# A change to a kernel

A Trainium2 kernel in raw Bass for eight cores. Each change is traced through the code before it is run; then its result is given, and at the end why.

## The inputs

From the reference program:

~~~python
D_MODEL = 1024
BATCH = 8
SEQ = 2048
DEPTH = 2
N_MIXERS = 2
HEAD_DIM = 64
HEADS_PER_GROUP = 5
DIL_WINDOWS = (128, 512, 2048)
DIL_RATES = (1, 4, 16)
N_GROUPS = len(DIL_RATES)
N_ATTN_HEADS = N_GROUPS * HEADS_PER_GROUP
ATTN_WIDTH = N_ATTN_HEADS * HEAD_DIM
BLOCK = 64
ROPE_THETA = 10000.0
CONV_WIDTH = 3
D_FF = 4 * D_MODEL
EPS = 1e-6
NEG_INF = -1e30
kernel_name = "hybrid_dilated_attn_shortconv_encoder"
def setup_inputs(seed: int = 0) -> dict:
    key = jax.random.key(seed)
    ks = jax.random.split(key, 20)
    f32 = jnp.float32
    def dense(k, fi, fo):
        return jax.random.normal(k, (fi, fo), f32) * fi ** -0.5
    def gain(k, n):
        return 1.0 + 0.02 * jax.random.normal(k, (n,), f32)
    return {
        "x": jax.random.normal(ks[0], (BATCH, SEQ, D_MODEL), f32),
        "l0_norm_mix": gain(ks[1], D_MODEL),
        "l0_w_qkv": dense(ks[2], D_MODEL, 3 * ATTN_WIDTH),
        "l0_q_norm": gain(ks[3], HEAD_DIM),
        "l0_k_norm": gain(ks[4], HEAD_DIM),
        "l0_w_o": dense(ks[5], ATTN_WIDTH, D_MODEL),
        "l0_norm_mlp": gain(ks[6], D_MODEL),
        "l0_w_up": dense(ks[7], D_MODEL, D_FF),
        "l0_w_down": dense(ks[8], D_FF, D_MODEL),
        "l1_norm_mix": gain(ks[9], D_MODEL),
        "l1_w_in": dense(ks[10], D_MODEL, 3 * D_MODEL),
        "l1_conv_w": jax.random.normal(ks[11], (CONV_WIDTH, D_MODEL), f32) * CONV_WIDTH ** -0.5,
        "l1_w_out": dense(ks[12], D_MODEL, D_MODEL),
        "l1_norm_mlp": gain(ks[13], D_MODEL),
        "l1_w_up": dense(ks[14], D_MODEL, D_FF),
        "l1_w_down": dense(ks[15], D_FF, D_MODEL),
        "final_norm": gain(ks[16], D_MODEL),
    }
~~~

## The kernel

This version passes the check below. Parts that the changes do not touch are left out, as marked.

~~~python
from contextlib import ExitStack
import numpy as np
import concourse.bass as bass
import concourse.mybir as mybir
from concourse.bass_utils import run_bass_kernel_spmd
F32 = mybir.dt.float32
BF16 = mybir.dt.bfloat16
AF = mybir.ActivationFunctionType
ALU = mybir.AluOpType
T = 2048
EPS = 1e-6
DILS = (1, 4, 16)
C_ON, C_O1, C_SEL, C_MB, C_M16, NCST = 0, 128, 256, 512, 1280, 1408
S_GN, S_GQ, S_CW, S_EPS, NSM = 0, 40, 44, 68, 70
U_HT, U_X, U_W, U_OT, U_V, U_DT, U_C = 0, 16384, 49152, 65536, 81920, 97280, 101376
U_SM = U_C + NCST
U_NB = U_SM + 192
U_RS = U_NB + 2048
U_END = 106416
A_E = U_W + 10752
A_B = (A_E + 12288, A_E + 16384, A_E + 20480, A_E + 36864)
H_E = A_E + 24576
CELL = 64
UNITS = [(0, 0), (1, 0), (2, 0), (2, 1), (1, 1), (0, 1)]
PMU = 5
FILL = 'v11 v10 p1 v20 v21 p2 p3 p4 p5 p6 p7'.split()
AHEAD = [0, 0, 0, 1, 1, 0, 0, 4]
PRI_P = [-1100, 300, 900, 3300, 4300, 4650, 6300, 6650]
PRI_R = [-150, 300, 1300, 2300, 3300, 4300, 6300, 6300]
PRI_V = [0, 800, 1310]
PRI_F = [5600, 7900]
PEB = [7]
PS_BASE = 1 << 20
class _Op:
    __slots__ = ("sbuf", "alts", "eng", "fn", "cost", "chan", "fill", "nbytes", "deps", "idx", "pri",
                 "pos", "sig", "sig_idx", "succ", "nwait", "ready", "start", "done", "waits")
class Prog:
    ENGS = ("pe", "act", "dve", "pool", "sp")
    def __init__(self):
        self.ops = []
        self.writer = {}
        self.readers = {}
        self.pri = 0.0
    @staticmethod
    def cells(rngs):
        for (half, lo, hi) in rngs:
            step = CELL if lo < PS_BASE else 1
            a, b = lo // step, (hi - 1) // step
            for h in ((0, 1) if half == 2 else (half,)):
                for c in range(a, b + 1):
                    yield (h, c) if lo < PS_BASE else (h + 4, c)
    def op(self, eng, fn, reads, writes, cost, chan=None, fill=None, nbytes=0):
        o = _Op()
        o.alts = eng if isinstance(eng, list) else [(eng, fn, cost)]
        o.eng, o.fn, o.cost = o.alts[0]
        o.chan, o.fill, o.nbytes = chan, fill, nbytes
        o.idx = len(self.ops)
        o.pri = self.pri
        o.sig = False
        deps = set()
        pe = o.eng == "pe"
        o.sbuf = all(r[1] < PS_BASE for r in reads)
        rc = list(self.cells(reads))
        wc = list(self.cells(writes))
        for c in rc:
            w = self.writer.get(c)
            if w is not None:
                deps.add(w)
            if c[0] >= 4 and not pe:
                deps.update(self.readers.get(c, ()))
        for c in wc:
            w = self.writer.get(c)
            if w is not None:
                deps.add(w)
            deps.update(self.readers.get(c, ()))
        for c in rc:
            self.readers.setdefault(c, set()).add(o)
        for c in wc:
            self.writer[c] = o
            self.readers[c] = set()
        deps.discard(o)
        if chan is not None:
            same = [d for d in deps if d.chan == chan and d.fill == fill]
            for d in same:
                deps.discard(d)
                deps |= d.deps
        o.deps = deps
        self.ops.append(o)
        return o
    LAT_PE, LAT_X, DMA_BW = 0.45, 0.2, 225e3
    def schedule(self):
        for o in self.ops:
            o.succ = []
            o.nwait = len(o.deps)
            o.ready = 0.0
        for o in self.ops:
            for d in o.deps:
                d.succ.append(o)
        avail = {e: set() for e in self.ENGS}
        def release(o):
            for a in o.alts:
                avail[a[0]].add(o)
        for o in self.ops:
            if o.nwait == 0:
                release(o)
        free = {e: 0.0 for e in self.ENGS}
        both = {"dve": 0.0, "pool": 0.0}
        hist, h0, full = [], 0, True
        qfree = {"sp": 0.0, "pool": 0.0, "act": 0.0}
        order = []
        n = len(self.ops)
        while len(order) < n:
            best = None
            for e in self.ENGS:
                m = min((o.ready for o in avail[e]), default=None)
                if m is None:
                    continue
                t = max(free[e], m)
                if best is None or t < best[0]:
                    best = (t, e)
            t, e = best
            pick = None
            for o in avail[e]:
                if o.ready <= t and (pick is None or (o.pri, o.idx) < (pick.pri, pick.idx)):
                    pick = o
            o = pick
            for a in o.alts:
                avail[a[0]].discard(o)
                if a[0] == e:
                    alt = a
            o.eng, o.fn, o.cost = alt
            if o.sbuf and e in both and o.chan is None:
                left = max(0.0, both["pool" if e == "dve" else "dve"] - t)
                o.cost += min(0.75 * left, 3 * o.cost) if e == "dve" else 0.25 * min(o.cost, left)
                both[e] = t + o.cost
            if e == "pe":
                while h0 < len(hist) and hist[h0][1] < t - 4:
                    h0 += 1
                load = sum(min(b, t) - max(a, t - 4) for a, b in hist[h0:]) / 4
                if full and load < 0.5 and t > 25:
                    full = False
                elif load > 0.93:
                    full = True
                if not full:
                    o.cost *= 2
                hist.append((t, t + o.cost))
            free[e] = t + o.cost
            if o.chan is not None:
                other = "pool" if e == "sp" else "sp"
                s = max(t + o.cost + 1.2, qfree[e])
                dur = o.nbytes / self.DMA_BW
                qfree[e] = s + dur + min(dur, max(0.0, qfree[other] - s))
                o.done = qfree[e] + 1.2
            else:
                o.done = t + o.cost
            o.start = t
            order.append(o)
            for s in o.succ:
                lat = 0.0
                if o.chan is None:
# ... lines 161 to 164 left out
                s.ready = max(s.ready, o.done + lat)
                s.nwait -= 1
                if s.nwait == 0:
                    release(s)
        self.order = order
        self.est = max(o.done for o in order)
    def emit(self, nc, stack):
# ... lines 172 to 183 left out
        for o in self.order:
            k = know[o.eng]
            need = {}
            for d in o.deps:
# ... lines 188 to 195 left out
                elif v == need[key][0]:
                    need[key][1].append(d)
            o.waits = []
            items = sorted(need.items(), key=lambda kv: -max(d.done for d in kv[1][1]))
            for key, (v, ds) in items:
                if k.get(key, -1) >= v:
                    continue
                k[key] = v
                o.waits.append((key, v, ds[0]))
                if key[0] == "e":
                    ds[0].sig = True
# ... lines 207 to 218 left out
        for e in self.ENGS:
            sems[("e", e)] = stack.enter_context(nc.semaphore("s_" + e))
        for c in count:
            sems[("c", c)] = stack.enter_context(nc.semaphore("c_" + c))
        block = stack.enter_context(nc.Block())
        chan_eng = {o.chan: o.eng for o in self.order if o.chan is not None}
        def run_stream(ename, eng):
            for o in streams[ename]:
                for key, v, d in o.waits:
                    eng.wait_ge(sems[key], 16 * v if key[0] == "c" else d.sig_idx)
                inst = o.fn(eng)
                if o.chan is not None:
                    inst.then_inc(sems[("c", o.chan)], 16)
                elif o.sig:
                    inst.then_inc(sems[("e", ename)], 1)
            for c, n in count.items():
                if chan_eng[c] == ename and know[ename].get(("c", c), 0) < n:
                    eng.wait_ge(sems[("c", c)], 16 * n)
# ... lines 237 to 241 left out
class _Ring:
    def __init__(self, ids):
        self.ids = list(ids)
        self.i = 0
    def next(self):
        b = self.ids[self.i % len(self.ids)]
        self.i += 1
        return b
class Buf:
    def __init__(self, arena, off, n, f32=False):
        assert off % 2 == 0 and off + n <= U_END, (off, n)
        self.off, self.n, self.f32 = off, n, f32
        self.ap = arena[:, off:off + n]
        if f32:
            self.ap = self.ap.bitcast(F32)
    def r(self, lo=0, hi=None, half=2):
        k = 2 if self.f32 else 1
        return (half, self.off + k * lo, self.off + (self.n if hi is None else k * hi))
def build_nc():
    nc = bass.Bass("TRN2", target_bir_lowering=False)
    def din(name, shape):
        return nc.dram_tensor(name, list(shape), F32, kind="ExternalInput").ap()
# ... lines 264 to 277 left out
    scr_d = nc.dram_tensor("scr", [2, 2, 4096], BF16, kind="Internal").ap()
    out_d = nc.dram_tensor("outT", [1024, T], F32, kind="ExternalOutput").ap()
    xv = xT_d.rearrange("(c p) t -> p c t", p=128)
    ov = out_d.rearrange("(c p) t -> p c t", p=128)
    with ExitStack() as st:
        arena = st.enter_context(nc.sbuf_tensor("arena", [128, U_END], BF16))
        psum = st.enter_context(nc.psum_tensor("psum", [128, 4096], F32))
        def B(off, n, f32=False):
            return Buf(arena, off, n, f32)
        def PS(b, lo=0, hi=512, rows=slice(0, 128)):
            return psum[rows, b * 512 + lo:b * 512 + hi]
        def PR(b, half=2, nb=1):
            return (half, PS_BASE + b, PS_BASE + b + nb)
        p = Prog()
        def c_act(n, src_psum=True):
            return 0.16 + 0.00083 * n if src_psum else 0.18 + 0.00089 * n
        def c_dve(n, fast):
            return 0.15 + 0.00053 * n if fast else 0.16 + 0.00104 * n
        def MMS(mms, R, W, scale=1.0):
            cost = 0.0
            for m in mms:
                nn = 1
                for s in m[2].shape[1:]:
                    nn *= s
                cost += max(nn, 100) / 2400.0 + 0.0015
            mms = list(mms)
            def fn(e):
                for (o, l, r, s0, s1) in mms:
                    i = e.matmul(o, lhsT=l, rhs=r, start=s0, stop=s1, skip_group_check=True)
                return i
            return p.op("pe", fn, R, W, cost * scale)
        def ACT(out, in_, func, R, W, n, scale=None, bias=None, ps=True):
            kw = {}
            if scale is not None:
                kw["scale"] = scale
            if bias is not None:
                kw["bias"] = bias
            return p.op("act", lambda e: e.activation(out=out, in_=in_, func=func, **kw), R, W,
                        c_act(n, ps) + (0.09 if scale is not None and not isinstance(scale, float) else 0))
        def TT(eng, out, in0, in1, op, R, W, n, fast=False):
            cost = c_dve(n, fast) if eng == "dve" else 0.35 + 0.002 * n
            return p.op(eng, lambda e: e.tensor_tensor(out=out, in0=in0, in1=in1, op=op), R, W, cost)
        def STT(out, in0, scalar, in1, op0, op1, R, W, n):
            return p.op("dve", lambda e: e.scalar_tensor_tensor(out=out, in0=in0, scalar=scalar, in1=in1,
                                                                op0=op0, op1=op1), R, W, c_dve(n, False) + 0.06)
        def CP(out, in_, R, W, n, engs=("act", "dve"), more=0.0):
            alts = []
            for e_ in engs:
                if e_ == "act":
                    alts.append(("act", lambda e: e.copy(out=out, in_=in_), c_act(n) + more))
                else:
                    alts.append((e_, lambda e: e.tensor_copy(out=out, in_=in_), c_dve(n, False) + more))
            return p.op(alts, None, R, W, None)
        def DMA(eng, out, in_, R, W, chan, fill, nbytes):
            return p.op(eng, lambda e: e.dma_start(out=out, in_=in_), R, W,
                        1.3 if eng == "sp" else 1.0, chan=chan, fill=fill, nbytes=nbytes)
        fills = {}
        def nfill(chan):
            fills[chan] = fills.get(chan, -1) + 1
            return fills[chan]
# ... lines 338 to 356 left out
        X = [[B(o + 1024 * i, 1024, True) for (o, k) in pt for i in range(k)] for pt in xparts]
        Wq = [B(U_W + 2048 * i, 2048) for i in range(3)]
        Wv = [B(U_W + 8704 + 2560 * i, 2560) for i in range(3)]
        Pb = [B(U_NB, 1024), B(U_NB + 1024, 1024), B(U_W + 6144, 1024), B(U_W + 7168, 1024)]
        oT = [B(U_OT + 2048 * u, 2048) for u in range(8)]
        Vb = [B(U_V + 5120 * g, 5120) for g in range(3)]
        dtots = [B(U_DT, 4096, True), B(U_HT + 12288, 4096, True)]
        cosf = B(U_DT, 4096, True)
        sinf = B(U_V + 10240, 4096, True)
        slots = [B(U_W + 4096 * i, 4096) for i in range(4)]
        onesN = cst.ap[:, C_ON:C_ON + 128]
        ones1 = cst.ap[:, C_O1:C_O1 + 128]
        CR1, CRS, CRM = cst.r(0, C_SEL), cst.r(C_SEL, C_MB), cst.r(C_MB, NCST)
        eps_ap = sm.ap[:, S_EPS:S_EPS + 1]
        def h_ap(kc, lo, n):
            return hT.ap[:, kc * 2048 + lo:kc * 2048 + lo + n]
        def h_r(kc, lo, n):
            return hT.r(kc * 2048 + lo, kc * 2048 + lo + n)
        def h_all(lo, n):
            return [h_r(kc, lo, n) for kc in range(8)]
        def xs(tt, c, lo, n):
            b = X[tt][c]
            return b.ap[:, lo:lo + n], b.r(lo, lo + n)
        def load_w(buf, dview, kc, cols_, chan, after=None):
            o = buf.ap[:, 0:kc * cols_].rearrange("p (c f) -> p c f", c=kc)
            d = DMA("pool", o, dview.rearrange("(c p) f -> p c f", p=128), [], [buf.r(0, kc * cols_)],
                    chan, nfill(chan), 128 * kc * cols_ * 4)
            if after is not None:
                d.deps.add(after)
            return o
# ... lines 387 to 409 left out
        def sq_at(gidx, c, c0, n):
            if gidx < 4:
                return h_ap(c, c0, n), h_r(c, c0, n)
            lo = n * c + 4096 * (c0 // 512 % 2)
            return hT.ap[:, lo:lo + n], hT.r(lo, lo + n)
        def norm_tile(gidx, src, c0, n, bank, out_fn, pool=False, on_pe=True, after=0):
            if not on_pe:
                square_sum(gidx, src, c0, n, bank)
            for c in range(8 if on_pe else 0):
                xa, xr = src(c)
                o, r_ = sq_at(gidx, c, c0, n)
                alts = [("act", lambda e, o=o, i=xa: e.activation(out=o, in_=i, func=AF.Square), c_act(n, False)),
                        ("dve", lambda e, o=o, i=xa: e.tensor_tensor(out=o, in0=i, in1=i, op=ALU.mult),
                         c_dve(n, False))]
                if pool:
                    alts.append(("pool", alts[1][1], 0.2 + 0.0019 * n))
                p.op(alts, None, [xr], [r_], None)
                MMS([(PS(bank, 0, n), onesN, o, c == 0, c == 7)], [CR1, r_], [PR(bank)])
            nb_ = (nrt[gidx] if gidx else nrs)[ni[0] % 2]
            ni[0] += 1
            rs = nb_.ap[:, 0:n]
            ACT(rs, PS(bank, 0, n), AF.Ln, [PR(bank), sm.r()], [nb_.r(0, n)], n, bias=eps_ap)
            ACT(rs, rs, AF.Exp, [nb_.r(0, n)], [nb_.r(0, n)], n, scale=-0.5, ps=False)
            p.pri += after
            for c in (0, 1, 4, 5, 2, 3, 6, 7):
                out_fn(gidx, c, c0, n, src(c), nb_)
            p.pri -= after
        def norm_to_hT(gidx, c, c0, n, src, nb_):
            STT(h_ap(c, c0, n), src[0], sm.ap[:, S_GN + gidx * 8 + c:S_GN + gidx * 8 + c + 1],
                nb_.ap[:, 0:n], ALU.mult, ALU.mult, [src[1], sm.r(), nb_.r(0, n)], [h_r(c, c0, n)], n)
        wq_ap = {}
        wv_ap = {}
        def load_wq(u):
            if u < 7:
                wq_ap[u] = load_w(Wq[u % 3], wqk_d[u], 8, 256, "wq%d" % (u % 3))
            else:
                wq_ap[u] = load_w(Wq[u % 3], wqk7_d, 8, 128, "wq%d" % (u % 3))
        def load_wv(g):
            wv_ap[g] = load_w(Wv[g], wv_d[g], 8, 320, "wv%d" % g)
        def load_x_chunk(tt):
            xb = Xin[tt]
            for hf in range(2):
                o = arena[:, xb[0].off + hf * 4096:xb[0].off + (hf + 1) * 4096].bitcast(F32)
                DMA("pool", o.rearrange("p (c t) -> p c t", c=4), xv[:, 4 * hf:4 * hf + 4, tt * 512:(tt + 1) * 512],
                    [], [xb[c].r() for c in range(4 * hf, 4 * hf + 4)], "xi%d" % (2 * tt + hf), 0, 1 << 20)
        p.pri = -1000
# ... lines 456 to 472 left out
        pp = _Ring([0, 1])
        def proj(u, whichs, tt, ring=None):
            W = wq_ap[u]
            rw = raws[u % 2]
            bs = [(w, (ring or pp).next()) for w in whichs]
            for ks in ([(kc,) for kc in range(8)] if len(bs) > 1 else [range(8)]):
                MMS([(PS(b), W[:, kc, 128 * w:128 * w + 128], h_ap(kc, tt * 512, 512), kc == 0, kc == 7)
                     for w, b in bs for kc in ks],
                    [Wq[u % 3].r()] + [h_r(kc, tt * 512, 512) for kc in ks], [PR(b) for w, b in bs])
            for w, b in bs:
                lo = 2048 * w + tt * 512
                CP(rw.ap[:, lo:lo + 512], PS(b), [PR(b)], [rw.r(lo, lo + 512)], 512)
# ... lines 485 to 526 left out
        rope_end = {}
        def rope_b(u, which, dst, rows=None):
            c0, c1 = 2048 * which, 2048 * which + 2048
            cs = slice(c0, c1)
# ... lines 531 to 542 left out
        def key_tile(g, kt):
            D = DILS[g]
            nb = 16 // D
            t0 = (kt // nb) + D * 128 * (kt % nb)
            return lambda a: a[:, t0:t0 + 127 * D + 1:D] if D > 1 else a[:, t0:t0 + 128]
        def vproj(g, kt, ring=None):
            W = wv_ap[g]
            sel = key_tile(g, kt)
            b = (ring or pp).next()
            rr = h_all(kt * 128, 128) if g == 0 else h_all(512 * (kt % 4), 512) if g == 1 else [hT.r()]
            MMS([(PS(b, 0, 320), sel(h_ap(kc, 0, 2048)), W[:, kc, :], kc == 0, kc == 7) for kc in range(8)],
                [Wv[g].r()] + rr, [PR(b)])
            CP(Vb[g].ap[:, kt * 320:(kt + 1) * 320], PS(b, 0, 320), [PR(b)],
               [Vb[g].r(kt * 320, (kt + 1) * 320)], 320)
        pP = _Ring(range(4))
        pS = _Ring([2, 4])
        pO = (6, 7)
        def mask_ap(off, dims):
            base = cst.ap[:, off:off + 1]
            return bass.AP(tensor=base.tensor, offset=base.offset, ap=[list(base.ap[0])] + dims)
        def attention(u, g, lanes, first, dtot, rings):
            D = DILS[g]
            nl = len(lanes)
            ncol = 128 if D == 16 else 256
            per = (512 if nl == 2 else 1024) // ncol
            def hs(h):
                return slice(64 * h, 64 * h + 64)
            nb = 16 // D
            wq = min(256, 128 * nb)
            def qsel(kt):
                r, b = kt // nb, kt % nb
                q0 = min(max(128 * b - 64, 0), 128 * nb - wq)
                t0 = r + D * q0
                return q0, (lambda a: a[:, t0:t0 + (wq - 1) * D + 1:D] if D > 1 else a[:, t0:t0 + wq])
            def contrib(kt, q0):
                if D == 16:
                    return [(kt // 4, (kt % 4) * 128, 0, 128)]
                if D == 4:
                    return [(kt // 4, q0, 0, 256)]
                out = []
                for B_ in range(q0 // 512, (q0 + 255) // 512 + 1):
                    lo, hi = max(q0, 512 * B_), min(q0 + 256, 512 * B_ + 512)
                    out.append((B_, lo - 512 * B_, lo - q0, hi - lo))
                return out
            need = {}
            for kt in range(16):
                for (B_, _, _, _) in contrib(kt, qsel(kt)[0]):
                    need[B_] = kt
            bo, bd = rings[0]
            cur = [0, True]
            late = []
            def out_mms(P, parts):
                nonlocal bo, bd
                B_, new = cur
                fin = need[B_] == parts[-1][1]
                mms = []
                for q, (i, kt, oc0, pc0, nn) in enumerate(parts):
                    st0, st1 = new and q == 0, fin and q == len(parts) - 1
                    for kind in range(2):
                        for l, (h, slot, qb, kb) in enumerate(lanes):
                            col = (l * 512 if nl == 2 else 0) + i * ncol
                            pa = P.ap[:, col + pc0:col + pc0 + nn]
                            if kind == 0:
                                mms.append((PS(bo, oc0, oc0 + nn, rows=hs(h)),
                                            Vb[g].ap[:, kt * 320 + slot * 64:kt * 320 + slot * 64 + 64],
                                            pa, st0, st1))
                            elif nl == 2:
                                mms.append((PS(bd, oc0, oc0 + nn, rows=hs(h)), ones1[:, 0:64], pa, st0, st1))
                            else:
                                mms.append((PS(bd, oc0, oc0 + nn), ones1, pa, st0, st1))
                wr = [PR(bo), PR(bd)] if nl == 2 else [PR(bo, lanes[0][0]), PR(bd)]
                MMS(mms, [P.r(), CR1] + [Vb[g].r(kt * 320, (kt + 1) * 320) for (_, kt, _, _, _) in parts], wr, 0.8)
                cur[1] = False
                if fin:
                    evacuate(B_)
                    cur[:] = [B_ + 1, True]
                    bo, bd = rings[(B_ + 1) % len(rings)]
            def evacuate(B_):
                rng = (0, 2048)
                bv = lambda a: a
                if D == 16:
                    tv = lambda a: a.rearrange("p (j s) -> p j s", s=16)[:, :, 4 * B_:4 * B_ + 4]
                    bv = lambda a: a.rearrange("p (s j) -> p j s", s=4)
                elif D == 4:
                    tv = lambda a: a[:, B_:B_ + 511 * 4 + 1:4]
                else:
                    tv = lambda a: a[:, 512 * B_:512 * B_ + 512]
                    rng = (512 * B_, 512 * B_ + 512)
                rows, half = (slice(0, 128), 2) if nl == 2 else (hs(lanes[0][0]), lanes[0][0])
                more = 0.0 if D == 1 else 0.7
                CP(tv(oT[u].ap[rows]), bv(PS(bo, rows=rows)), [PR(bo, half)], [oT[u].r(*rng, half=half)], 512, more=more)
                if first:
                    CP(tv(dtot.ap), bv(PS(bd)), [PR(bd)], [dtot.r(*rng)], 512, more=more / 2)
                else:
                    TT("dve", tv(dtot.ap), tv(dtot.ap), bv(PS(bd)), ALU.add,
                       [PR(bd), dtot.r(*rng)], [dtot.r(*rng)], 512)
            m0 = C_MB
            last = nb - 1
            on_pe = u >= PMU
            for s in range(16 // per):
                kts = list(range(s * per, (s + 1) * per))
                mms = []
                rd = []
                sb = pS.next()
                kinds = [0 if (k % (last + 1)) == 0 else (2 if (k % (last + 1)) == last else 1) for k in kts]
                for q in range(2 if on_pe else 0):
# ... lines 649 to 668 left out
                P = Pb[pP.next()]
# ... lines 670 to 695 left out
                by_block = {}
                for i, kt in enumerate(kts):
                    for (B_, oc0, pc0, nn) in contrib(kt, qsel(kt)[0]):
                        by_block.setdefault(B_, []).append((i, kt, oc0, pc0, nn))
                late += [(B_, P, by_block[B_]) for B_ in sorted(by_block)]
                while late:
                    now = [x for x in late if x[0] == cur[0]]
                    if not now:
                        break
                    late = [x for x in late if x[0] != cur[0]]
                    for (_, P_, parts) in now:
                        out_mms(P_, parts)
                yield
        def finalize(units, lo, n, dtot):
            a, r_ = dtot.ap[:, lo:lo + n], dtot.r(lo, lo + n)
            ACT(a, a, AF.Ln, [r_], [r_], n, ps=False)
            ACT(a, a, AF.Exp, [r_], [r_], n, scale=-1.0, ps=False)
            for u in units:
                rows, half = (slice(0, 64), 0) if u == 7 else (slice(0, 128), 2)
                o = oT[u].ap[rows, lo:lo + n]
                rr = oT[u].r(lo, lo + n, half)
                TT("dve", o, o, dtot.ap[rows, lo:lo + n], ALU.mult, [rr, dtot.r(lo, lo + n, half)], [rr], n)
        start_ring = _Ring(range(6))
        for tt in range(4):
# ... lines 720 to 724 left out
            p.pri = -100
            for kt in range(4 * tt, 4 * tt + 4):
                vproj(0, kt, start_ring)
        p.pri = -300
# ... lines 729 to 735 left out
        def unit_rope(u):
            rope_a(u)
            if u < 7:
                for w in range(2):
                    rope_b(u, w, [(qk[u % 2][w], 2)])
            else:
                a, b_ = qk[u % 2]
                rope_b(u, 0, [(a, 0), (b_, 0)], [(slice(0, 64), 0, 0), (slice(64, 128), 1, 1)])
        def unit_rope(u):
            rope_a(u)
            if u < 7:
                for w in range(2):
                    rope_b(u, w, [(qk[u % 2][w], 2)])
            else:
                a, b_ = qk[u % 2]
                rope_b(u, 0, [(a, 0), (b_, 0)], [(slice(0, 64), 0, 0), (slice(64, 128), 1, 1)])
        UG = [0, 1, 2, 0, 1, 2]
        USL = [(0, 1)] * 3 + [(2, 3)] * 3
        def proj_tiles(u):
            def one(w, tt):
                p.pri = PRI_P[u]
                if (w, tt) == (0, 0) and u + 2 < 8:
                    load_wq(u + 2)
                proj(u, (w,), tt)
            return [lambda w=w, tt=tt: one(w, tt) for w in range(2 if u < 7 else 1) for tt in range(4)]
        def v_tiles(g, pri):
            def one(kt):
                p.pri = pri
                vproj(g, kt)
            return [lambda kt=kt: one(kt) for kt in sorted(range(16), key=lambda k: k % (4 if g == 1 else 16))]
        def run(*steps):
            live = list(steps)
            while live:
                live = [g for g in live if next(g, g) is not g]
        def unit_att(u):
            p.pri = 1000 * u
            if u == PMU:
                DMA("pool", cst.ap[:, C_MB:NCST], bias_d[:, 0:NCST - C_MB], [], [CRM], "bias", 0,
                    128 * (NCST - C_MB) * 4)
                DMA("pool", ident.ap, bias_d[:, NCST - C_MB:], [], [ident.r()], "ident", 0, 1 << 16)
            q_, k_ = qk[u % 2]
            if u < 6:
                g, pr = UNITS[u]
                run(attention(u, g, [(0, 2 * pr, q_, k_), (1, 2 * pr + 1, q_, k_)], u % 3 == 0, dtots[0], [pO]))
                if u % 3 == 2:
                    p.pri = PRI_F[u // 3]
                    for tt in range(4):
                        finalize([u - 2, u - 1, u], tt * 512, 512, dtots[0])
            elif u == 6:
                p.op("pool", lambda e, a=dtots[1].ap: e.memset(a, 0.0), [], [dtots[1].r()], 2.5)
                run(attention(6, 1, [(0, 4, q_, k_)], False, dtots[1], [pO]),
                    attention(6, 2, [(1, 4, q_, k_)], False, dtots[1], [(0, 1)]))
            else:
                run(attention(7, 0, [(0, 4, q_, k_)], False, dtots[1], [pO, (0, 1)]))
        wo_t = [B(U_W + 9728 + 1024 * i, 1024) for i in range(6)] + [B(U_V + 11264, 1024), B(U_V + 10240, 1024)]
        def load_wo(us):
            for i in us:
                DMA("pool", wo_t[i].ap, wo_d[i], [], [wo_t[i].r()], "wo%d" % i, 0, 128 * 4096)
        nxr = [0]
        def load_x(tt):
            c = 0
            for (off, k) in xparts[tt]:
                while k:
                    m = min(k, 4)
                    o = arena[:, off:off + 1024 * m].bitcast(F32).rearrange("p (c t) -> p c t", c=m)
                    DMA("pool", o, xv[:, c:c + m, tt * 512:(tt + 1) * 512],
                        [], [X[tt][i].r() for i in range(c, c + m)], "xr%d" % nxr[0], 0, m << 18)
                    nxr[0], c, off, k = nxr[0] + 1, c + m, off + 1024 * m, k - m
        def add_x(tt, c, lo, n, b):
            xa, xr = xs(tt, c, lo, n)
            TT("dve", xa, xa, PS(b, 0, n), ALU.add, [xr, PR(b)], [xr], n)
        def wo_mm(b, oc, tt, us, part):
            cs, cols = slice(oc * 128, (oc + 1) * 128), slice(tt * 512, (tt + 1) * 512)
            K = [64 if u == 7 else 128 for u in us]
            MMS([(PS(b), wo_t[u].ap[0:k, cs], oT[u].ap[0:k, cols], u == us[0] and part != 1,
                  u == us[-1] and part != 0) for u, k in zip(us, K)],
                [wo_t[u].r(half=0 if u == 7 else 2) for u in us] +
                [oT[u].r(tt * 512, tt * 512 + 512, 0 if u == 7 else 2) for u in us], [PR(b)])
        fill, mark = [], {0: AHEAD[0]}
# ... lines 815 to 838 left out
                    load_x(2)
                    load_wo((6, 7))
            fill[i]()
        unit_att(7)
        p.pri = 7500
        load_x(3)
        main = _Ring(range(8))
        def norm_x(gidx, tt, lo, n, fn):
            norm_tile(gidx, lambda c: xs(tt, c, lo, n), tt * 512 + lo, n, main.next(), fn, on_pe=gidx in (1, 3) or tt > 1 or (gidx == 4 and tt), after=11)
        hE = [[B(H_E + 6144 * q + 2048 * i, 2048) for i in range(3)] for q in range(2)]
        aB = [B(o, 4096) for o in A_B]
        aE = [[B(A_E + 6144 * q + 1536 * m, 1536) for q in range(2)] for m in range(4)]
        We = [B(U_W + 1536 * i, 1536) for i in range(2)]
# ... lines 852 to 854 left out
        ri, wn, en, pn = [0], [0], [0], [0]
        def ew(out, a, b, op, n, engs=("dve",)):
            alts = [(e_, lambda e: e.tensor_tensor(out=out[0], in0=a[0], in1=b[0], op=op),
                     c_dve(n, True) if e_ == "dve" else 0.25 + 0.002 * n) for e_ in engs]
            p.op(alts, None, a[1] + b[1], out[1], None)
        def two(x, y):
            (ax, rx), (ay, ry) = x, y
            return bass.AP(tensor=ax.tensor, offset=ax.offset,
                           ap=[list(ax.ap[0]), [ay.offset - ax.offset, 2]] + [list(d) for d in ax.ap[1:]]), rx + ry
        def h_sums(q):
            def blk(j, tt, k):
                v = hT.ap[:, j * 8192:(j + 1) * 8192].rearrange("p (k t) -> p k t", k=4)
                return v[:, k:k + 2, tt * 512:tt * 512 + 512], [h_r(4 * j + k + i, tt * 512, 512) for i in range(2)]
            for k in (0, 2):
                b11, b12, b21, b22 = [blk(j, 2 * q + n, k) for j in range(2) for n in range(2)]
                t2, t4, t3 = [(b.ap.rearrange("p (k t) -> p k t", k=4)[:, k:k + 2, :], [b.r(512 * k, 512 * k + 1024)])
                              for b in hE[q]]
                ew(t3, b12, b22, ALU.subtract, 1024)
                ew(b12, b11, b12, ALU.subtract, 1024)
                ew(t2, b22, b12, ALU.add, 1024)
                ew(t4, b21, t2, ALU.subtract, 1024)
        def a_sums(m, q):
            b11, b12, b21, b22 = [(a, [r]) for j in range(2) for a, r in [a_blk(m, j, 2 * q + n) for n in range(2)]]
            t2, t4, t3 = [(aE[m][q].ap[:, 512 * i:512 * i + 512], [aE[m][q].r(512 * i, 512 * i + 512)])
                          for i in range(3)]
            ew(two(t3, b12), two(b12, b11), two(b22, b12), ALU.subtract, 1024)
            ew(t2, b22, b12, ALU.add, 512)
            ew(t4, b21, t2, ALU.subtract, 512)
        A11, A12, S1, A22, S2, S3, S4, A21 = range(8)
        class Weights:
            def __init__(w, dview, pri, buf=None, ext=None, after=None):
                keep, p.pri = p.pri, pri
                if buf is None:
                    i = wn[0] % 3
                    wn[0] += 1
                    buf, chan = Ws[i], "w%d" % i
                else:
                    buf, chan = buf
                if ext is None:
                    ext = We[en[0] % 2]
                    en[0] += 1
                lo = [(buf, 0), (buf, 512), (buf, 1024), (buf, 1536), (ext, 0), (ext, 512), (ext, 1024), (buf, 1024)]
                if ext.n == 2048:
                    lo[2] = (ext, 1536)
                w.at = [(b.ap[:, x:x + 512], [b.r(x, x + 512)]) for b, x in lo]
                d = DMA("pool", buf.ap, dview, [], [buf.r()], chan, nfill(chan), 1 << 20)
                if after is not None:
                    d.deps.add(after)
                engs = ("dve",)
                b = w.at
                if ext.n == 2048 or ext.off < buf.off or ext.off > buf.off:
                    ew(two(b[S3], b[S1]), two(b[A11], b[A21]), two(b[A21], b[A22]), ALU.add, 1024, engs)
                else:
                    ew(b[S3], b[A11], b[A21], ALU.add, 512, engs)
                    ew(b[S1], b[A21], b[A22], ALU.add, 512, engs)
                ew(b[S2], b[A11], b[S1], ALU.add, 512, engs)
                ew(b[S4], b[A12], b[S2], ALU.add, 512, engs)
                p.pri = keep
            def lhs(w, x, kp):
                return w.at[x][0][:, 128 * kp:128 * kp + 128]
# ... lines 915 to 918 left out
            def prod(bank, x, name, fresh):
                aps, rr = zip(*[Bop(name, kp) for kp in range(4)])
                MMS([(PS(bank), W.lhs(x, kp), aps[kp], fresh and kp == 0, kp == 3) for kp in range(4)],
                    W.at[x][1] + list(rr), [PR(bank)])
# ... lines 923 to 949 left out
        def h_op(q):
            def get(name, kp):
                if name in ("T2", "T3", "T4"):
                    b = hE[q][{"T2": 0, "T4": 1, "T3": 2}[name]]
                    return b.ap[:, 512 * kp:512 * kp + 512], b.r(512 * kp, 512 * kp + 512)
                kc, tt = {"11": (kp, 2 * q), "21": (4 + kp, 2 * q), "T1": (kp, 2 * q + 1),
                          "22": (4 + kp, 2 * q + 1)}[name]
                return h_ap(kc, tt * 512, 512), h_r(kc, tt * 512, 512)
            return get
        def a_blk(m, j, tt):
            lo = 2048 * j + 512 * tt
            return aB[m].ap[:, lo:lo + 512], aB[m].r(lo, lo + 512)
        def a_op(q):
            def get(name, kp):
                if name in ("T2", "T3", "T4"):
                    i = {"T2": 0, "T4": 1, "T3": 2}[name]
                    return aE[kp][q].ap[:, 512 * i:512 * i + 512], aE[kp][q].r(512 * i, 512 * i + 512)
                j, n = {"11": (0, 0), "21": (1, 0), "T1": (0, 1), "22": (1, 1)}[name]
                return a_blk(kp, j, 2 * q + n)
            return get
        def up_evac(m, q, pri, comb):
            done = []
            def evac(i, n, b, more=None):
                r = rb_[ri[0] % 4]
                ri[0] += 1
# ... lines 975 to 989 left out
        def down_evac(mp, q):
            def evac(i, n, b, more=None):
                add_x(2 * q + n, 2 * mp + i, 0, 512, b)
                if more is not None:
                    xa, xr = xs(2 * q + n, 2 * mp + i, 0, 512)
                    TT("dve", xa, xa, more.ap, ALU.subtract, [xr, more.r()], [xr], 512)
            return evac
        def mlp(l, base, plain, tail):
            z = aE[0][1].off
            wn[0] = 0
            for pr in range(4):
                b0 = base + 1000 * pr
                steps = {}
                for m in range(4):
# ... lines 1004 to 1008 left out
                    W = Weights(wup_d[l][4 * pr + m], pri - 120, buf, ext, rope_end[7] if l == pr == 0 and m < 2 else None)
# ... lines 1010 to 1018 left out
                if pr < 3:
                    for m in range(4):
                        pri = b0 + 50 * m
                        W = Weights(wdn_d[l][pr, m], pri - 120)
# ... lines 1023 to 1033 left out
                for k, (tt, lo, n) in enumerate(plain):
                    p.pri = pri + 10 + 10 * k
                    for oc in range(8):
                        b, i = main.next(), oc % 2
                        W = W4[oc // 2]
                        mms, rr = [], [r for x in (A11, A12, A21, A22) for r in W.at[x][1]]
                        for kp in range(4):
                            for j in range(2):
# ... lines 1042 to 1044 left out
                                rr.append(ar)
                        MMS(mms, rr, [PR(b)])
                        add_x(tt, oc, lo, n, b)
                    p.pri += 5
                    tail(tt, lo, n)
        def a_raw(m, j, tt, lo, n):
            lo += 2048 * j + 512 * tt
            return aB[m].ap[:, lo:lo + n], aB[m].r(lo, lo + n)
        for tt in range(4):
            p.pri = 8000 + 10 * tt
            finalize([6, 7], tt * 512, 512, dtots[1])
        for tt in range(4):
            p.pri = 8000 + 10 * tt
            for oc in range(8):
                b = main.next()
                wo_mm(b, oc, tt, range(6), 0)
                wo_mm(b, oc, tt, (6, 7), 1)
                add_x(tt, oc, 0, 512, b)
            p.pri = 8000 + 10 * tt + 5
            norm_x(1, tt, 0, 512, norm_to_hT)
            if tt % 2:
                p.pri = 8000 + 10 * tt + 17
                h_sums(tt // 2)
# ... lines 1068 to 1071 left out
        def next_slot(dview, kc, cols_):
            i = wk["n"] % 3
            wk["n"] += 1
            return load_w(slots[i], dview, kc, cols_, "s%d" % i), slots[i]
# ... lines 1076 to 1080 left out
        p.pri = 20000
# ... lines 1082 to 1119 left out
        for tt in range(4):
            p.pri = 21000 + 10 * tt
            for oc in range(8):
                b = main.next()
                def mm(kc):
                    return (PS(b), wout_t[kc].ap[:, oc * 128:(oc + 1) * 128],
                            zT.ap[:, kc * 2048 + tt * 512:kc * 2048 + tt * 512 + 512], kc == 0, kc == 7)
                def zr(kc):
                    return zT.r(kc * 2048 + tt * 512, kc * 2048 + tt * 512 + 512)
# ... lines 1129 to 1156 left out
HROWS = np.arange(64) // 2 + 32 * (np.arange(64) % 2)
def _consts():
    half = 32
    inv = (np.float32(10000.0) ** (-np.arange(half, dtype=np.float32) / np.float32(half))).astype(np.float32)
    pos = np.arange(T, dtype=np.float32)
# ... lines 1162 to 1179 left out
    bd = np.kron(np.eye(2), np.full((64, 64), 1.0 / 64)).astype(np.float32)
    bias = np.concatenate([-30000.0 * (1.0 - cst[:, C_MB:NCST]), np.eye(128)], axis=1).astype(np.float32)
    return cst, rope, bd, bias
def _up_blocks(w):
    return np.ascontiguousarray(w.reshape(2, 4, 128, 16, 2, 128).transpose(3, 2, 4, 0, 1, 5)).reshape(16, 128, 2048)
def _down_blocks(w):
    return np.ascontiguousarray(
        w.reshape(4, 4, 2, 128, 4, 2, 128).transpose(0, 4, 3, 5, 2, 1, 6)).reshape(4, 4, 128, 2048)
def _prep_shared(inp):
# ... lines 1189 to 1191 left out
    units = [(g, (2 * pr, 2 * pr + 1)) for g, pr in UNITS]
# ... lines 1193 to 1210 left out
    for i, gv in enumerate([gq, gk, gq[partner], gk[partner]]):
        sm[:, S_GQ + i] = np.tile(gv[HROWS], 2)
# ... lines 1213 to 1221 left out
    cst, rope, bd, bias = _consts()
# ... lines 1223 to 1227 left out
    }
def run(inputs, n_cores=8):
    x = np.asarray(inputs["x"], dtype=np.float32)
    shared = _prep_shared(inputs)
    nc = build_nc()
    in_maps = []
    for b in range(n_cores):
        m = dict(shared)
        m["xT"] = np.ascontiguousarray(x[b].T)
        in_maps.append(m)
    res = run_bass_kernel_spmd(nc, in_maps, core_ids=list(range(n_cores)))
    out = np.stack([np.ascontiguousarray(r["outT"].T) for r in res.results], axis=0)
    return out.astype(np.float32)
def kernel(**inputs):
    return run(inputs, n_cores=8)
~~~

## The check

Each version is built for the chip and then run in the instruction-level simulator with its race detector on. The run must end, and the outputs must be finite and agree with the reference within bounds. A version can fail by a data race, a semaphore race, a deadlock, NaN or inf, wrong values, a read of memory that it has not written, or a refusal by the build. The simulator fills memory that was never written with NaN and refuses most reads of bytes that still belong to an earlier tile.

## Change 1, to the kernel above

~~~diff
--- before.py
+++ after.py
@@ -28,12 +28,14 @@
 PRI_P = [-1100, 300, 900, 3300, 4300, 4650, 6300, 6650]
 PRI_R = [-150, 300, 1300, 2300, 3300, 4300, 6300, 6300]
 PRI_V = [0, 800, 1310]
-PRI_F = [5600, 7900]
+PRI_F = [5600, 6900]
+EARLY = (0, 1)
+BACK = (0, 1)
 PEB = [7]
 PS_BASE = 1 << 20
 class _Op:
     __slots__ = ("sbuf", "alts", "eng", "fn", "cost", "chan", "fill", "nbytes", "deps", "idx", "pri",
-                 "pos", "sig", "sig_idx", "succ", "nwait", "ready", "start", "done", "waits")
+                 "cells", "pos", "sig", "sig_idx", "succ", "nwait", "ready", "start", "done", "waits")
 class Prog:
     ENGS = ("pe", "act", "dve", "pool", "sp")
     def __init__(self):
@@ -57,6 +59,7 @@
         o.idx = len(self.ops)
         o.pri = self.pri
         o.sig = False
+        o.cells = 0.0
         deps = set()
         pe = o.eng == "pe"
         o.sbuf = all(r[1] < PS_BASE for r in reads)
@@ -105,7 +108,7 @@
                 release(o)
         free = {e: 0.0 for e in self.ENGS}
         both = {"dve": 0.0, "pool": 0.0}
-        hist, h0, full = [], 0, True
+        span, mark, work, full = 8192 / 2400.0, 30.0, 0.0, True
         qfree = {"sp": 0.0, "pool": 0.0, "act": 0.0}
         order = []
         n = len(self.ops)
@@ -134,16 +137,11 @@
                 o.cost += min(0.75 * left, 3 * o.cost) if e == "dve" else 0.25 * min(o.cost, left)
                 both[e] = t + o.cost
             if e == "pe":
-                while h0 < len(hist) and hist[h0][1] < t - 4:
-                    h0 += 1
-                load = sum(min(b, t) - max(a, t - 4) for a, b in hist[h0:]) / 4
-                if full and load < 0.5 and t > 25:
-                    full = False
-                elif load > 0.93:
-                    full = True
+                while t >= mark:
+                    full, work, mark = work >= 1.3, 0.0, mark + span
                 if not full:
                     o.cost *= 2
-                hist.append((t, t + o.cost))
+                work += o.cells
             free[e] = t + o.cost
             if o.chan is not None:
                 other = "pool" if e == "sp" else "sp"
@@ -294,18 +292,23 @@
         def c_dve(n, fast):
             return 0.15 + 0.00053 * n if fast else 0.16 + 0.00104 * n
         def MMS(mms, R, W, scale=1.0):
-            cost = 0.0
+            cost = cells = 0.0
             for m in mms:
-                nn = 1
+                nn, mm = 1, 1
                 for s in m[2].shape[1:]:
                     nn *= s
+                for s in m[1].shape[1:]:
+                    mm *= s
                 cost += max(nn, 100) / 2400.0 + 0.0015
+                cells += nn / 2400.0 * m[1].shape[0] * mm / 16384.0
             mms = list(mms)
             def fn(e):
                 for (o, l, r, s0, s1) in mms:
                     i = e.matmul(o, lhsT=l, rhs=r, start=s0, stop=s1, skip_group_check=True)
                 return i
-            return p.op("pe", fn, R, W, cost * scale)
+            o = p.op("pe", fn, R, W, cost * scale)
+            o.cells = cells
+            return o
         def ACT(out, in_, func, R, W, n, scale=None, bias=None, ps=True):
             kw = {}
             if scale is not None:
@@ -598,19 +601,23 @@
                 mms = []
                 for q, (i, kt, oc0, pc0, nn) in enumerate(parts):
                     st0, st1 = new and q == 0, fin and q == len(parts) - 1
-                    for kind in range(2):
+                    for kind in range(nl):
                         for l, (h, slot, qb, kb) in enumerate(lanes):
                             col = (l * 512 if nl == 2 else 0) + i * ncol
                             pa = P.ap[:, col + pc0:col + pc0 + nn]
+                            if nl == 1:
+                                v = Vb[g].ap[:, kt * 320 + slot * 64:kt * 320 + slot * 64 + 64]
+                                vo = bass.AP(tensor=v.tensor, offset=v.offset,
+                                             ap=[list(v.ap[0]), [ones1.offset - v.offset, 2], [1, 64]])
+                                mms.append((PS(bo, oc0, oc0 + nn), vo, pa, st0, st1))
+                                continue
                             if kind == 0:
                                 mms.append((PS(bo, oc0, oc0 + nn, rows=hs(h)),
                                             Vb[g].ap[:, kt * 320 + slot * 64:kt * 320 + slot * 64 + 64],
                                             pa, st0, st1))
-                            elif nl == 2:
+                            else:
                                 mms.append((PS(bd, oc0, oc0 + nn, rows=hs(h)), ones1[:, 0:64], pa, st0, st1))
-                            else:
-                                mms.append((PS(bd, oc0, oc0 + nn), ones1, pa, st0, st1))
-                wr = [PR(bo), PR(bd)] if nl == 2 else [PR(bo, lanes[0][0]), PR(bd)]
+                wr = [PR(bo), PR(bd)] if nl == 2 else [PR(bo)]
                 MMS(mms, [P.r(), CR1] + [Vb[g].r(kt * 320, (kt + 1) * 320) for (_, kt, _, _, _) in parts], wr, 0.8)
                 cur[1] = False
                 if fin:
@@ -630,6 +637,11 @@
                     rng = (512 * B_, 512 * B_ + 512)
                 rows, half = (slice(0, 128), 2) if nl == 2 else (hs(lanes[0][0]), lanes[0][0])
                 more = 0.0 if D == 1 else 0.7
+                if nl == 1:
+                    CP(tv(oT[u].ap[rows]), bv(PS(bo, rows=hs(0))), [PR(bo, 0)], [oT[u].r(*rng, half=half)], 512, more=more)
+                    TT("dve", tv(dtot.ap[hs(1)]), tv(dtot.ap[hs(1)]), bv(PS(bo, rows=hs(1))), ALU.add,
+                       [PR(bo, 1), dtot.r(*rng, half=1)], [dtot.r(*rng, half=1)], 512)
+                    return
                 CP(tv(oT[u].ap[rows]), bv(PS(bo, rows=rows)), [PR(bo, half)], [oT[u].r(*rng, half=half)], 512, more=more)
                 if first:
                     CP(tv(dtot.ap), bv(PS(bd)), [PR(bd)], [dtot.r(*rng)], 512, more=more / 2)
@@ -708,8 +720,14 @@
                 yield
         def finalize(units, lo, n, dtot):
             a, r_ = dtot.ap[:, lo:lo + n], dtot.r(lo, lo + n)
-            ACT(a, a, AF.Ln, [r_], [r_], n, ps=False)
-            ACT(a, a, AF.Exp, [r_], [r_], n, scale=-1.0, ps=False)
+            if 7 in units:
+                b, rb = dtot.ap[64:128, lo:lo + n], dtot.r(lo, lo + n, 1)
+                ACT(b, b, AF.Ln, [rb], [rb], n, ps=False)
+                ACT(dtot.ap[0:64, lo:lo + n], b, AF.Exp, [rb], [dtot.r(lo, lo + n, 0)], n, scale=-1.0, ps=False)
+                ACT(b, b, AF.Exp, [rb], [rb], n, scale=-1.0, ps=False)
+            else:
+                ACT(a, a, AF.Ln, [r_], [r_], n, ps=False)
+                ACT(a, a, AF.Exp, [r_], [r_], n, scale=-1.0, ps=False)
             for u in units:
                 rows, half = (slice(0, 64), 0) if u == 7 else (slice(0, 128), 2)
                 o = oT[u].ap[rows, lo:lo + n]
@@ -782,11 +800,11 @@
                     for tt in range(4):
                         finalize([u - 2, u - 1, u], tt * 512, 512, dtots[0])
             elif u == 6:
-                p.op("pool", lambda e, a=dtots[1].ap: e.memset(a, 0.0), [], [dtots[1].r()], 2.5)
-                run(attention(6, 1, [(0, 4, q_, k_)], False, dtots[1], [pO]),
-                    attention(6, 2, [(1, 4, q_, k_)], False, dtots[1], [(0, 1)]))
+                p.op("pool", lambda e, a=dtots[1].ap[64:128]: e.memset(a, 0.0), [], [dtots[1].r(half=1)], 2.5)
+                run(attention(6, 1, [(0, 4, q_, k_)], False, dtots[1], [(6, 6)]),
+                    attention(6, 2, [(1, 4, q_, k_)], False, dtots[1], [(7, 7)]))
             else:
-                run(attention(7, 0, [(0, 4, q_, k_)], False, dtots[1], [pO, (0, 1)]))
+                run(attention(7, 0, [(0, 4, q_, k_)], False, dtots[1], [(6, 6), (7, 7)]))
         wo_t = [B(U_W + 9728 + 1024 * i, 1024) for i in range(6)] + [B(U_V + 11264, 1024), B(U_V + 10240, 1024)]
         def load_wo(us):
             for i in us:
@@ -842,6 +860,12 @@
         unit_att(7)
         p.pri = 7500
         load_x(3)
+        for tt in EARLY:
+            p.pri = 7600 + 10 * tt
+            for oc in range(8):
+                b = pp.next()
+                wo_mm(b, oc, tt, range(6), 2)
+                add_x(tt, oc, 0, 512, b)
         main = _Ring(range(8))
         def norm_x(gidx, tt, lo, n, fn):
             norm_tile(gidx, lambda c: xs(tt, c, lo, n), tt * 512 + lo, n, main.next(), fn, on_pe=gidx in (1, 3) or tt > 1 or (gidx == 4 and tt), after=11)
@@ -1057,8 +1081,15 @@
             p.pri = 8000 + 10 * tt
             for oc in range(8):
                 b = main.next()
-                wo_mm(b, oc, tt, range(6), 0)
-                wo_mm(b, oc, tt, (6, 7), 1)
+                if tt in EARLY and oc % 2 in BACK:
+                    xa, xr = xs(tt, oc, 0, 512)
+                    ACT(PS(b), xa, AF.Copy, [xr], [PR(b)], 512, scale=1.0, ps=False)
+                    wo_mm(b, oc, tt, (6, 7), 1)
+                    ACT(xa, PS(b), AF.Copy, [PR(b)], [xr], 512, scale=1.0)
+                    continue
+                if tt not in EARLY:
+                    wo_mm(b, oc, tt, range(6), 0)
+                wo_mm(b, oc, tt, (6, 7), 2 if tt in EARLY else 1)
                 add_x(tt, oc, 0, 512, b)
             p.pri = 8000 + 10 * tt + 5
             norm_x(1, tt, 0, 512, norm_to_hT)
~~~

### Trace

1. Hunks in order.
 - Constants: `PRI_F[1]` goes from 7900 to 6900; `EARLY` and `BACK` are new; `_Op` gains a slot `cells`, set to 0.0 in `op`.
 - `schedule`: `hist`/`h0` give way to a windowed clock model with `work += o.cells`.
 - `MMS`: also computes `cells` and returns `o`.
 - `out_mms`: with one lane, one matmul per part, with stationary `vo` = 64 V columns plus 64 columns of `ones1`, into 128 rows of `bo`.
 - `evacuate`: with one lane, rows 0-63 of `bo` go to `oT`, and rows 64-127 are added into dtot rows 64-127.
 - `finalize`: a form for units 6 and 7.
 - `unit_att`: memset of half 1 only; rings (6,6) and (7,7).
 - New early loop: units 0-5 for tt 0,1 on banks 0,1, added into x.
 - Main wo loop: for tt 0,1 ScalarE writes x into the bank, matmuls of units 6,7 follow with start false, and ScalarE copies back.

2. Scheduler. Does the new model break an order? It alters only costs. `while t >= mark` ends because `mark` grows by 3.41. An op is released only at `nwait == 0`, so the order stays topological, and waits follow `o.deps`. The `_Op.cells` slot is on another class than `Prog.cells`. In `MMS`, the `o` inside `fn` is local to `fn`, so `o = p.op(...)` is safe. `m[1].shape` exists, as every lhsT is an AP. The parts of `schedule` and `emit` left out are not guessed at.

3. The operand `vo`. For g=0, kt=0, slot 4: `v.offset` is 81920 + 256 = 82176 in the row, `ones1` is at 101376 + 128 = 101504, and the step is 19328 elements. For g=2, kt=15: v is at 92160 + 4800 + 256 = 97216 and the step is 4288. Is the step legal? The Trainium skill's SBUF page gives a 16-bit `step_elem` that fails at 32768; 19328 is below. That page also warns that later dims stay on the same partition; 82176 + 19328 + 63 is inside the row of 106416, so this is the intended reading. Two by 64 gives 128 stationary columns for 128 output rows. Whether the builder takes a stationary with two free dims is not shown by a printed line; a small risk stays. Reads: `CR1` covers cst 0 to 256, hence `ones1`, and `Vb[g].r(...)` covers V. Both are declared.

4. The accumulation flags. Unit 7, D=1: `contrib` for kt=0 gives block 0, columns 0-255. kt=1 has q0=64; a middle kt=4 has q0=448, giving block 0 columns 448-511 and block 1 columns 0-191; kt=15 has q0=1792, giving block 3 columns 256-511. Start is true only for the first part while `new`. Later parts meet clear bits and overwrite, or set bits and add. With one matmul per part, no second start clears the first. Unit 6, D=16: four 128-column parts per block, with the first alone starting. `for kind in range(nl)` is 2 for two lanes and 1 for one, so two-lane units emit what they did.

5. One bank per lane, reused. Ring (6,6) has length one: block B+1 starts in bank 6 after block B. `evacuate` declares `[PR(bo, 0)]` and `[PR(bo, 1)]`; the next `out_mms` writes `PR(bo)`, both halves, so it waits for both reads. Lanes of unit 6 use banks 6 and 7, while scores use 2-5. May the copy on ScalarE and the add on VectorE read bank 6 together? Nothing orders them, but rows 0-63 and 64-127 are different quadrants. The PSUM page of the Trainium skill says different quadrants of one bank run clean together. This is no collision.

6. The values of the denominators. `ones1` columns land in rows 64-127 whichever lane runs. Unit 6 lane 0 adds group 1, lane 1 adds group 2, unit 7 adds group 0. All go to dtot rows 64-127 through `dtot.ap[hs(1)]`, where in0, in1 and out all start at partition 64. The adds share cells of half 1, so they are ordered. The memset writes half 1 before the first add. Does anything read dtot rows 0-63 unwritten? `finalize` writes them with `ACT(dtot.ap[0:64, ...], b, AF.Exp, ...)` before the multiplies. That Exp reads the logarithm in `b`; the last Exp overwrites `b` and has a write-after-read dep on it through `rb`. Both halves end with the reciprocal. This closes.

7. Lane 1 of unit 6: the old output was PSUM rows 64-127, the new is rows 0-63, copied to `oT[6]` rows 64-127 since `rows = hs(1)`. Input starts at partition 0 and output at 64, both quadrant starts with 64 rows. The Trainium skill gives no rule against differing input and output quadrants. Unit 7 has h=0, rows 0-63 both ways. The declared half agrees.

8. The early loop. `wo_mm(..., range(6), 2)`: start is `u == 0 and 2 != 1`, true; stop at u=5, true. Banks alternate 0,1 from `pp`, and unit 6 no longer uses them. oT 0-5 are finalized in `unit_att(2)` and `unit_att(5)`, traced before. Who writes `wo_t[0..5]` and X[0], X[1]? The printed fill shows `load_x(2)` and `load_wo((6, 7))`; the other loads are in lines left out, and since 2 is loaded there, 0 and 1 plausibly come earlier. If traced earlier, the cells order them. This rests on unseen lines.

9. The seed through PSUM. With BACK = (0, 1) every oc of tt 0,1 takes it. `part` 1 makes start false for unit 6 and unit 7. The PSUM page warns that ScalarE writes do not set bits: x survives only where the bit is set, otherwise the matmul overwrites it. So each of banks 0-7 needs all 512 columns set in all quadrants.
 - tt=0: oc 0..7 take banks 0..7. Banks 0,1: the last matmuls are early ones, start true, 512 columns, 128 rows; all set.
 - Banks 6,7: unit 7 blocks 2 and 3, 128 rows, the parts covering 0-511 by step 4; all set. Under the old form this too held rows of both banks.
 - Banks 2-5: scores of unit 7. If each key tile started with start true, the bits of its neighbours would be cleared and x lost. `on_pe = u >= PMU` holds for 7, and `for q in range(2 if on_pe else 0)` runs once per bank, putting the bias in by matmul. The flags are in lines left out. For the scores to add to the bias in every column, however, the bits must be set in each; a start per key tile would erase the bias's bits. All columns are therefore set, if unit 7 masks correctly as in the passing code.
 - norm after tt=0 takes bank 0: `PS(bank, 0, 512)`, start at c=0, full.
 - tt=1: oc 0..6 take banks 1..7 and oc 7 takes bank 0; all were last written full by tt=0 or the norm. Set again.

10. Order of the seed. ScalarE write declares `[PR(b)]` as write; the matmul writes `[PR(b)]` and so depends on it; the copy back reads `[PR(b)]` and writes `xr`. The seed reads `xr` after the early `add_x`. Fp32 into PSUM is a legal 4-byte write, and scale is a float. The norm then reads `xr` written by the copy. Ordered.

11. Sum for tt 0,1: x + units 0-5 in X, then seed + units 6,7 gives the whole, once each. tt 2,3 keep parts 0 then 1 and `add_x`. No doubling.

12. Weighing. No printed line leads to a fault. The riskiest access is the start-false matmul onto the ScalarE seed; full-width last writers in each bank close it, with banks 2-5 resting on the bias matmuls (step 9). Next is the two-dim stationary `vo`, within the 16-bit step. The forecast is a pass; were it to fail, lost x as wrong values or a refusal of `vo` would be the likeliest.

Verdict before the run: it passes the check (chance of passing: 80 in 100).

### Result

The version was refused by the build.

~~~text
AssertionError: matmul: the stationary operand (lhsT) lowers to [[106416, 128], [14208, 2], [1, 64]], which must be a [K, M] pattern with exactly one free dimension (got 3 dims including the partition dim); slice or rearrange lhsT so its free dims merge (the compiler back end: "RHS AP can only have one free dimension")
  line 235, in emit: block.tensor(lambda e: run_stream("pe", e))
  line 235, in <lambda>: block.tensor(lambda e: run_stream("pe", e))
  line 227, in run_stream: inst = o.fn(eng)
  line 307, in fn: i = e.matmul(o, lhsT=l, rhs=r, start=s0, stop=s1, skip_group_check=True)
~~~

## Trying a fix

Steps 3 and 12 of the trace named this risk. The message's `[14208, 2], [1, 64]` is `vo`: 101504 - 87296, V of group 1, slot 4, kt=0, in unit 6. A stationary operand takes one free dimension here, in a matmul without a DoubleRow mode. A repair must load V and `ones1` separately while both results stay in `bo`.

~~~diff
--- before.py
+++ after.py
@@ -608,7 +608,6 @@
                             if nl == 1:
                                 v = Vb[g].ap[:, kt * 320 + slot * 64:kt * 320 + slot * 64 + 64]
-                                vo = bass.AP(tensor=v.tensor, offset=v.offset,
-                                             ap=[list(v.ap[0]), [ones1.offset - v.offset, 2], [1, 64]])
-                                mms.append((PS(bo, oc0, oc0 + nn), vo, pa, st0, st1))
+                                mms.append((PS(bo, oc0, oc0 + nn, rows=hs(0)), v, pa, st0, st1))
+                                mms.append((PS(bo, oc0, oc0 + nn, rows=hs(1)), ones1[:, 0:64], pa, st0, st1))
                                 continue
                             if kind == 0:
~~~

Each stationary is now a plain 64-column slice, the form that two-lane units already use. The two starts clear different quadrants, so neither loses the other's sums, and together they set the bits of all 128 rows in banks 6 and 7. The declared reads and writes cover both. Matmuls per part rise from one to two. What the refusal hid remains: the ScalarE seed in banks 2-5, whose score flags are left out, and loads of `wo_t` and X on unseen lines. Chance of passing: 77 in 100.

The patched version passed the check.

The run confirms that the build takes both 64-column stationaries and that the check passes; it was not run on a chip. The patch cures the fault and gives up the joining of V and `ones1` in one matmul; the V result and the denominators of each block still share one bank in the one-lane units. "A repair must load V and `ones1` separately" is too strong: a rearranged buffer with both in 128 adjacent columns would also give one free dimension.

## Why change 1 failed

The deciding rule comes from the message: outside the fp8 DoubleRow modes, the stationary operand must be a `[K, M]` pattern with exactly one free dimension, counted after dims that can merge have merged. Before the change the one-lane branch obeyed it by using a 64-column V slice and `ones1` in separate matmuls. Scheduling had finished; the assertion came when `emit` reached `e.matmul`.

On a chip. The build refuses this version, so no program exists and nothing reaches a chip.

The trace in hindsight. Step 3 met the fault and left it open: "Whether the builder takes a stationary with two free dims is not shown by a printed line; a small risk stays." It tested the size of the step against 16 bits and the row length, then treated dimensionality as minor. Two dims here merge only if the outer step equals the inner run of 64, and the steps that it had computed, 19328 and 4288, are right and already rule that out. Every other `lhsT` in the printed code whose slice is shown has one free dimension, such as `ones1[:, 0:64]` or the strided `sel(h_ap(kc, 0, 2048))` of `vproj`, which should have made this the leading suspicion.

Step 12's "No printed line leads to a fault" is false: the printed lines of the diff that build `vo` give two free dims that cannot merge. It ranked a refusal of `vo` only as an alternative and called the seed the riskiest access. That order was wrong. The seed and the early output products remain in the patched version, which passed, so they were no second fault there.

To carry over. When a change hand-builds a matmul's stationary operand to join two separate regions, count its free dims after merging: an outer step that differs from the inner run's length leaves two, and outside the fp8 DoubleRow modes this builder takes exactly one. A step that fits its 16-bit field does not settle this.
